# A change to a kernel

A Trainium2 kernel in Tile for eight cores. Each change is traced through the code before it is run; then its result is given, and at the end why.

## The inputs

From the reference program:

~~~python
D_MODEL = 2048
BATCH = 1
SEQ = 512
DEPTH = 1
GRID_W = 64
CTX_LEN = 256
CHUNK = 128
ROWS_PER_CHUNK = CHUNK // GRID_W
MIX_W = D_MODEL
A_WIDTH = MIX_W // 2
A_HEADS = 8
A_HEAD_DIM = A_WIDTH // A_HEADS
B_WIDTH = MIX_W - A_WIDTH
B_HEADS = 4
B_DV = B_WIDTH // B_HEADS
B_DK = B_DV // 2
B_KEY_W = B_HEADS * B_DK
GATE_RANK = 16
GATE_TAU = 16.0
FFN_HIDDEN = -(-8 * D_MODEL // (3 * 256)) * 256
P_IN = 2 * A_WIDTH + 2 * B_KEY_W + 2 * B_WIDTH + 2 * GATE_RANK
EPS = 1e-6
kernel_name = 'hybrid_gmlp_gla_prefix_dit'
_drawn_inputs = setup_float32
def setup_float32(seed: int = 0) -> dict:
    key = jax.random.key(0)
    ks = iter(jax.random.split(key, 32))
    f32 = jnp.float32
    def nrm(shape, scale=1.0):
        return jax.random.normal(next(ks), shape, f32) * scale
    def gain(shape):
        return 1.0 + nrm(shape, 0.05)
    L = DEPTH
    return {
        'x': nrm((BATCH, SEQ, D_MODEL)),
        'c': nrm((BATCH, D_MODEL)),
        'ctx': nrm((BATCH, CTX_LEN, D_MODEL)),
        'c_ctx': nrm((D_MODEL,)),
        'w_mod': nrm((L, D_MODEL, 6 * D_MODEL), 0.5 * D_MODEL ** -0.5),
        'b_mod': nrm((L, 6 * D_MODEL), 0.01),
        'g_pre_mix': gain((L, D_MODEL)),
        'g_post_mix': gain((L, D_MODEL)),
        'g_pre_ffn': gain((L, D_MODEL)),
        'g_post_ffn': gain((L, D_MODEL)),
        'w_in': nrm((L, D_MODEL, P_IN), D_MODEL ** -0.5),
        'gmlp_ln_g': gain((L, A_WIDTH)),
        'gmlp_ln_b': nrm((L, A_WIDTH), 0.01),
        'gmlp_ws': nrm((L, A_HEADS, CHUNK, CHUNK), CHUNK ** -0.5),
        'gmlp_bs': gain((L, A_HEADS, CHUNK)),
        'gla_wd2_fwd': nrm((L, GATE_RANK, B_KEY_W), GATE_RANK ** -0.5),
        'gla_bd_fwd': nrm((L, B_KEY_W), 0.1),
        'gla_wd2_bwd': nrm((L, GATE_RANK, B_KEY_W), GATE_RANK ** -0.5),
        'gla_bd_bwd': nrm((L, B_KEY_W), 0.1),
        'gla_out_g': gain((L, B_WIDTH)),
        'w_out': nrm((L, MIX_W, D_MODEL), MIX_W ** -0.5),
        'w_ffn_in': nrm((L, D_MODEL, 2 * FFN_HIDDEN), D_MODEL ** -0.5),
        'w_ffn_out': nrm((L, FFN_HIDDEN, D_MODEL), FFN_HIDDEN ** -0.5),
    }
def setup_float32(seed=0):
    import zlib
    import numpy as np
    out = dict(_drawn_inputs(seed))
    spreads = {}
    factors = {'ctx': 2.773,
     'c_ctx': 4.233,
     'b_mod': 3.519,
     'g_post_mix': 3.499,
     'g_pre_ffn': 2.853,
     'g_post_ffn': 3.79,
     'gmlp_ln_g': 6.208,
     'gmlp_ln_b': 64.0,
     'gmlp_bs': 6.447,
     'gla_wd2_fwd': 3.473,
     'gla_bd_fwd': 8.0,
     'gla_wd2_bwd': 2.837,
     'gla_bd_bwd': 8.0,
     'gla_out_g': 6.951}
    for name, (base, spread) in spreads.items():
        noise = np.random.default_rng([zlib.crc32(name.encode()), seed]).standard_normal(out[name].shape)
        drawn = base * np.exp(spread * noise) if base else spread * noise
        out[name] = __import__('jax').numpy.asarray(drawn.astype(out[name].dtype))
    for name, factor in factors.items():
        out[name] = (out[name] * factor).astype(out[name].dtype)
    return out
def setup_inputs():
    return {k: jnp.asarray(v).astype(jnp.bfloat16) for k, v in setup_float32(0).items()}
~~~

## The kernel

This version passes the check below. Parts that the changes do not touch are left out, as marked.

~~~python
import contextlib
import numpy as np
import concourse.bass as bass
from concourse import mybir
BF = mybir.dt.bfloat16
F32 = mybir.dt.float32
AF = mybir.ActivationFunctionType
OP = mybir.AluOpType
ORDERED = {mybir.EngineType.Activation, mybir.EngineType.SP, mybir.EngineType.Pool, mybir.EngineType.PE}
RG = [list(range(8))]
D = 2048
KT = 16
# ... lines 13 to 18 left out
def _decay_tables():
    t = np.arange(128)
    tabs = np.zeros((128, 2, 640), np.float32)
    for d in range(2):
        def span(lo, hi):
            return ((t >= lo) & (t < hi)).astype(np.float32)
        for i in range(128):
            if d == 0:
                a = span(i + 1, 64) if i < 64 else span(64, i + 1)
                s = (i // 64) * 64
                b = span(i + 1, s + 32) if i < s + 32 else span(s + 32, i + 1)
                iq, ik = span(0, i + 1), span(i + 1, 128)
                m = (i // 32) * 32 + 16
                dd = span(m, i + 1) if i >= m else -span(i + 1, m)
            else:
                a = span(64, i) if i >= 64 else span(i, 64)
                s = (i // 64) * 64
                b = span(s + 32, i) if i >= s + 32 else span(i, s + 32)
                iq, ik = span(i, 128), span(0, i)
                m = (i // 32) * 32 + 16
                dd = span(i, m) if i < m else -span(m, i)
            tabs[:, d, i] = a
            tabs[:, d, 128 + i] = b
            tabs[:, d, 256 + i] = iq
            tabs[:, d, 384 + i] = ik
            tabs[:, d, 512 + i] = dd
    return tabs / 16.0
def _consts():
    ident = np.eye(128, dtype=np.float32)
    j = np.arange(128)[:, None]
    i = np.arange(128)[None, :]
    maskf = (j <= i).astype(np.float32)
    maskb = (j >= i).astype(np.float32)
# ... lines 52 to 67 stand in the diff
class Mem:
    def __init__(self, pool):
        self.pool, self.n = pool, 0
    def at(self, off, shape, dt, name):
        return self.pool.tile(list(shape), dt, name=name, tag=name, offset=off)
def kernel(tc, ins, outs):
    import ml_dtypes
# ... lines 75 to 77 left out
    ctab = nc.inline_tensor(_consts().astype(bf), name="ctab")
    ps_tab = np.zeros((8, 8, 128), np.float32)
# ... lines 80 to 82 left out
    pid = nc.sync.partition_id()
    dma = nc.sync.dma_start
    with tc.sbuf_pool(name="small", bufs=1) as sm, tc.sbuf_pool(name="big", bufs=1) as bigp, \
            tc.psum_pool(name="psum", bufs=8) as pp, contextlib.ExitStack() as order:
        order.enter_context(tc.manual_schedule(engines=ORDERED))
        def ps(shape, dt=F32):
            return pp.tile(list(shape), dt, name="ps", tag="ps")
        def t(shape, dt, name, bufs=None):
            if bufs:
                return sm.tile(list(shape), dt, name=name, tag=name, bufs=bufs)
            return sm.tile(list(shape), dt, name=name, tag=name)
        big = Mem(bigp)
        mm = nc.tensor.matmul
# ... lines 96 to 102 left out
        wm2 = big.at(R4, [128, 3, KT, 256], BF, "wm2")
        xT = big.at(R3, [128, KT, 768], BF, "xT")
        win = big.at(R2, [128, KT, 544], BF, "win")
        wug = big.at(R7, [128, KT, 256], BF, "wug")
# ... lines 107 to 114 left out
        cst = t([128, C_W], BF, "cst")
        rows = t([40, 128], BF, "rows")
        rowb = t([8, 128], BF, "rowb")
        ident = cst[:, C_ID:C_ID + 128]
        tabs = cst[:, C_TAB:C_TAB + 1280].rearrange("p (d m) -> p d m", d=2)
        wmod = ins["w_mod"]
        bmod = ins["b_mod"]
        xd, cd = ins["x"], ins["ctx"]
        wi = ins["w_in"]
        W_D, W_K, W_VV, W_V, W_Q = 0, 32, 160, 288, 416
        def ldw(dst0, n, src, parts=1):
            kn = KT // parts
            for p in range(parts):
                dma(out=win[:, kn * p:kn * p + kn, dst0:dst0 + n], in_=wi[0, 128 * kn * p:128 * kn * (p + 1), src].rearrange("(k p) c -> p k c", p=128))
        def ldm(kh, m):
            dma(out=wm1[kh][m][:], in_=wmod[0, 1024 * kh:1024 * kh + 1024, bass.ds(pid * 256 + 2048 * m, 256)].rearrange("(k p) c -> p k c", p=128))
        dma(out=xown[0:64, :], in_=xd[0, bass.ds(pid * 64, 64), :])
# ... lines 132 to 138 stand in the diff
            dma(out=rowb[2 * m:2 * m + 2, :], in_=bmod[0, bass.ds(pid * 256 + 2048 * m, 256)].rearrange("(h p) -> h p", p=128))
        dma(out=rowb[4:6, :], in_=ins["g_pre_mix"][0, bass.ds(pid * 256, 256)].rearrange("(h p) -> h p", p=128))
        dma(out=rowb[6:7, :], in_=ins["gla_out_g"][:, bass.ds(pid * 128, 128)])
        dma(out=rowb[7:8, :], in_=ins["gmlp_ln_g"][:, bass.ds(pid * 128, 128)])
        ldm(1, 0)
        ldm(1, 1)
        def ldk(h):
            dma(out=win[:, 8 * h:8 * h + 8, W_K:W_K + 128], in_=wi[0, 1024 * h:1024 * h + 1024, bass.ds((pid // 2) * 128 + 2560, 128)].rearrange("(k p) c -> p k c", p=128))
        ldk(0)
        wd2s = t([32, 256], BF, "wd2s")
        nc.vector.memset(wd2s[:], 0.0)
        bd = t([1, 256], BF, "bd")
        ws = t([128, 128], BF, "ws")
# ... lines 152 to 166 stand in the diff
        half_t = t([128, 4], F32, "half_t")
        nc.vector.memset(half_t[:], -0.5)
# ... lines 169 to 183 stand in the diff
        cc = c1.__enter__()
        s_mod, s_ss = cc.sems[0:2]
        s_x = cc.sems[2:6]
        lnexp = lambda: nc.scalar.preload_act_table_set("natural_log_exp_and_others")
        lnexp()
        ss = t([96, 2], F32, "ss")
        nc.scalar.activation(junk[:], xown[:, 0:1024], AF.Square, accum_out=ss[:, 0:1])
        nc.vector.tensor_tensor_reduce(out=junk2[:], in0=xown[:, 1024:2048], in1=xown[:, 1024:2048], scale=1.0, scalar=0.0, op0=OP.mult, op1=OP.add, accum_out=ss[:, 1:2])
        ms = t([96, 1], F32, "ms")
        nc.vector.tensor_tensor(out=ms[:], in0=ss[:, 0:1], in1=ss[:, 1:2], op=OP.add)
        rs = t([96, 1], F32, "rs")
        nc.scalar.activation(rs[:], ms[:], AF.Ln, scale=1.0 / D, bias=eps_t[0:96, :])
        nc.scalar.activation(rs[:], rs[:], AF.Exp, scale=-0.5)
        diag = t([96, 96], BF, "diag")
        nc.vector.tensor_scalar(out=diag[:], in0=ident[0:96, 0:96], scalar1=rs[:], scalar2=None, op0=OP.mult)
# ... lines 199 to 202 left out
        kD = [big.at(R6 + 8192 + 4096 * d, [128, 4, 4, 128], BF, "kD%d" % d) for d in range(2)]
        for d in range(2):
            for z in (kA, kB, kD):
                nc.gpsimd.memset(z[d][:], 0.0)
        pcr = ps([128, 32], BF)
        nc.tensor.transpose(pcr[:], rows[0:32, :], ident[0:32, 0:32])
# ... lines 209 to 215 stand in the diff
            for k in range(4):
                mm(px[:, k, :], lhsT=xown[:, 128 * (4 * q + k):128 * (4 * q + k) + 128], rhs=diag[:], start=True, stop=True)
            if q % 2 == 0:
                nc.vector.tensor_copy(xsb[q][:], px[:])
            else:
                nc.scalar.copy(xsb[q][:], px[:])
# ... lines 222 to 225 left out
        prb = ps([128, 8], BF)
        nc.tensor.transpose(prb[:], rowb[:], ident[0:8, 0:8])
        colb = t([128, 8], F32, "colb")
        nc.vector.tensor_copy(colb[:], prb[:])
        pm = [[ps([128, 2]) for h in range(2)] for m in range(2)]
        for kh in range(2):
            for m in (0, 1):
                for h in range(2):
                    for k in range(8):
                        mm(pm[m][h][:], lhsT=wm1[kh][m][:, k, 128 * h:128 * h + 128], rhs=cs[:, :, 8 * kh + k], start=(kh == 0 and k == 0), stop=(kh == 1 and k == 7))
        msend = t([128, 2, 2, 2], F32, "msend")
        b1 = t([128, 2], F32, "b1")
        nc.vector.tensor_scalar(out=b1[:], in0=colb[:, 2:4], scalar1=1.0, scalar2=None, op0=OP.add)
        for h in range(2):
            nc.vector.tensor_scalar(out=msend[:, h, 1, :], in0=pm[0][h][:], scalar1=colb[:, h:h + 1], scalar2=None, op0=OP.add)
            nc.vector.tensor_scalar(out=msend[:, h, 0, :], in0=pm[1][h][:], scalar1=b1[:, h:h + 1], scalar2=colb[:, 4 + h:5 + h], op0=OP.add, op1=OP.mult)
# ... lines 242 to 246 left out
        dma(out=wd2s[0:16, 0:128], in_=ins["gla_wd2_fwd"][0, :, bass.ds((pid // 2) * 128, 128)])
        dma(out=wd2s[16:32, 128:256], in_=ins["gla_wd2_bwd"][0, :, bass.ds((pid // 2) * 128, 128)])
        dma(out=bd[:, 0:128], in_=ins["gla_bd_fwd"][:, bass.ds((pid // 2) * 128, 128)])
        dma(out=bd[:, 128:256], in_=ins["gla_bd_bwd"][:, bass.ds((pid // 2) * 128, 128)])
        send_x(2)
        send_x(3)
# ... lines 253 to 259 stand in the diff
        dma(out=wug[:, :, 128:256], in_=wi[0, :, bass.ds(pid * 128 + 4096, 128)].rearrange("(k p) c -> p k c", p=128))
        dma(out=ws[:], in_=ins["gmlp_ws"][0, bass.ds(pid, 1), :, :].rearrange("o i j -> (o i) j"))
# ... lines 262 to 276 stand in the diff
            for (c0, c1_, w, s0, s1) in ((0, 256, 1, 64, 96), (256, 768, 0, 0, 64)):
                dst = xT[:, k, c0:c1_].rearrange("p (r c) -> p r c", r=8)
                sc, sh = modT[:, R, 4 * h + w:4 * h + w + 1], modT[:, R, 4 * h + 2 + w:4 * h + 3 + w]
                if w == 0 or k % 4 == 3:
                    nc.vector.tensor_scalar(out=dst, in0=src[:, :, s0:s1], scalar1=sc, scalar2=sh, op0=OP.mult, op1=OP.add)
                else:
                    nc.scalar.activation(dst, src[:, :, s0:s1], AF.Identity, scale=sc, bias=sh)
        GOFF = R5
        E1 = [big.at(GOFF + 4096 * d, [128, 4, 4, 128], BF, "E1%d" % d) for d in range(2)]
        EDq = [big.at(GOFF + 8192 + 1024 * d, [128, 4, 128], BF, "EDq%d" % d) for d in range(2)]
        EDk = [big.at(GOFF + 10240 + 1024 * d, [128, 4, 128], BF, "EDk%d" % d) for d in range(2)]
        qD = [big.at(GOFF + 12288 + 1024 * d, [128, 4, 128], BF, "qD%d" % d) for d in range(2)]
        qI = [big.at(GOFF + 14336 + 1024 * d, [128, 4, 128], BF, "qI%d" % d) for d in range(2)]
        kI = [big.at(GOFF + 16384 + 1536 * d, [128, 6, 128], BF, "kI%d" % d) for d in range(2)]
        kIN = [big.at(GOFF + 19456 + 1536 * d, [128, 6, 128], BF, "kIN%d" % d) for d in range(2)]
        scS = [big.at(GOFF + 22528 + 1024 * d, [128, 4, 128], BF, "scS%d" % d) for d in range(2)]
        Sf = [[big.at(GOFF + 28672 + 2048 * d + 512 * n, [128, 128], F32, "Sf%d%d" % (d, n)) for n in range(4)] for d in range(2)]
        Sb = [big.at(GOFF + 25600 + 1024 * d, [128, 4, 128], BF, "Sb%d" % d) for d in range(2)]
        Sc = [big.at(GOFF + 24576 + 512 * d, [128, 128], F32, "Sc%d" % d) for d in range(2)]
        EC = big.at(GOFF + 27648, [128, 2, 2, 128], BF, "EC")
        Dc = [big.at(GOFF + 28672 + 2048 * d, [128, 4, 128], F32, "Dc%d" % d) for d in range(2)]
        la = big.at(GOFF + 32768, [128, 6, 256], BF, "la")
        kT = big.at(GOFF + 35840, [128, 768], BF, "kT")
        vv = big.at(GOFF + 37376, [128, 6, 128], BF, "vv")
        qT = big.at(GOFF + 38912, [128, 512], BF, "qT")
        def proj(w0, c0, c1_):
            p = ps([128, c1_ - c0])
# ... lines 304 to 314 stand in the diff
                for g4 in range(4):
                    k = 4 * kk + g4
                    mm(pd[32 * g4:32 * g4 + 32, :], lhsT=win[:, k, W_D:W_D + 32], rhs=xT[:, k, c0:c1_], start=(kk == 0), stop=(kk == 3), tile_position=(0, 32 * g4))
        def kproj(kk):
            for (pd, c0, c1_) in ((pkc_, 0, 256), (pkx_, 256, 768)):
                for k in range(4 * kk, 4 * kk + 4):
# ... lines 321 to 327 stand in the diff
        nc.vector.tensor_copy(dT[:, 256:768], pdx[:])
        wd2 = t([128, 256], BF, "wd2")
        pwd = ps([128, 256])
        mm(pwd[:], lhsT=cst[0:32, C_REP:C_REP + 128], rhs=wd2s[:], start=True, stop=True)
        nc.scalar.copy(wd2[:], pwd[:])
        kproj(2)
        for pr in range(3):
            pl = ps([128, 2, 256])
            mm(pl[:], lhsT=ones[0:1, :], rhs=bd[:].unsqueeze(1).to_broadcast([1, 2, 256]), start=True, stop=False)
            for c in range(2):
                n = 2 * pr + c
                mm(pl[:, c, :], lhsT=dT[:, 128 * n:128 * n + 128], rhs=wd2[:], start=False, stop=(c == 1))
            az = azs[pr]
            nc.scalar.activation(az[:], pl[:], AF.Abs)
            nc.scalar.activation(az[:], az[:], AF.Exp, scale=-1.0)
            nc.scalar.activation(az[:], az[:], AF.Ln, bias=1.0)
            nc.vector.scalar_tensor_tensor(out=la[:, 2 * pr:2 * pr + 2, :], in0=pl[:], scalar=0.0, in1=az[:], op0=OP.min, op1=OP.subtract)
# ... lines 345 to 348 left out
        nc.vector.tensor_scalar(out=qT[:], in0=pk[:], scalar1=128.0 ** -0.5, scalar2=None, op0=OP.mult)
        tot = t([128, 2, 6], F32, "tot")
# ... lines 351 to 354 left out
        def mul(o, a, b):
            nc.vector.tensor_tensor(out=o, in0=a, in1=b, op=OP.mult)
        def e1(d, n):
            pe = ps([128, 512])
            mm(pe[:], lhsT=la[:, 2 + n, 128 * d:128 * d + 128], rhs=tabs[:, d, 0:512], start=True, stop=True)
            nc.scalar.activation(E1[d][:, n, :, :].rearrange("p g i -> p (g i)"), pe[:], AF.Exp)
        def ed(d):
            pdd = ps([128, 4, 128])
            for n in range(4):
                mm(pdd[:, n, :], lhsT=la[:, 2 + n, 128 * d:128 * d + 128], rhs=tabs[:, d, 512:640], start=True, stop=True)
            nc.vector.tensor_scalar(out=Dc[d][:], in0=pdd[:], scalar1=CLAMP, scalar2=-CLAMP, op0=OP.min, op1=OP.max)
            nc.scalar.activation(EDq[d][:], Dc[d][:], AF.Exp)
            nc.scalar.activation(EDk[d][:], Dc[d][:], AF.Exp, scale=-1.0)
        def vtile(n):
            pv = ps([128, 256])
            c0 = 256 + 128 * n
            for k in range(KT):
                mm(pv[:], lhsT=xT[:, k, c0:c0 + 128], rhs=win[:, k, W_VV:W_VV + 256], start=(k == 0), stop=(k == KT - 1))
            nc.vector.tensor_copy(vv[:, 2 + n, :], pv[:, 0:128])
# ... lines 374 to 388 left out
        pt_ = ps([128, 2, 6])
        for d in range(2):
            for n in range(6):
                mm(pt_[:, d, n:n + 1], lhsT=la[:, n, 128 * d:128 * d + 128], rhs=cst[:, C_TOT:C_TOT + 1], start=True, stop=True)
        nc.scalar.activation(tot[:], pt_[:], AF.Exp)
        pc = ps([128, 2, 2, 128])
        for d in range(2):
            for n in range(2):
                mm(pc[:, d, n, :], lhsT=la[:, n, 128 * d:128 * d + 128], rhs=tabs[:, d, 384:512], start=True, stop=True)
# ... lines 398 to 402 left out
        pv = ps([128, 2, 128])
        for n in range(2):
            for k in range(KT):
                mm(pv[:, n, :], lhsT=xT[:, k, 128 * n:128 * n + 128], rhs=win[:, k, W_VV:W_VV + 128], start=(k == 0), stop=(k == KT - 1))
        nc.vector.tensor_copy(vv[:, 0:2, :], pv[:])
        ed(0)
        for n in range(4):
            e1(1, n)
        muls(0)
        vtile(0)
# ... lines 413 to 422 stand in the diff
            for n in need:
                nc.tensor.transpose(ptr[:, n, :], kI[d][:, n, :], ident)
# ... lines 425 to 445 stand in the diff
                for b in range(4):
                    mm(psc[:, n, 32 * b:32 * b + 32], lhsT=kD[d][:, n, b, :], rhs=qD[d][:, n, 32 * b:32 * b + 32], start=(n == 0 and b == 0), stop=False)
                for b in range(2):
                    q0 = 64 * b + (32 if d == 0 else 0)
                    mm(psc[:, n, q0:q0 + 32], lhsT=kB[d][:, n, b, :], rhs=qB[d][:, n, b, :], start=False, stop=False)
                ql = 64 if d == 0 else 0
                mm(psc[:, n, ql:ql + 64], lhsT=kA[d][:, n, :], rhs=qA[d][:, n, :], start=False, stop=(n == 3))
            msk = cst[:, C_MF + 128 * d:C_MF + 128 * d + 128].unsqueeze(1).to_broadcast([128, 4, 128])
            nc.vector.tensor_tensor(out=scS[d][:], in0=psc[:], in1=msk, op=OP.mult)
# ... lines 455 to 457 left out
        def ug(n):
            c0 = 256 + 128 * n
            def proj_t(j):
                p = ps([128, 128])
                for k in range(KT):
                    mm(p[:], lhsT=wug[:, k, 128 * j:128 * j + 128], rhs=xT[:, k, c0:c0 + 128], start=(k == 0), stop=(k == KT - 1))
# ... lines 464 to 466 left out
            yield
            p = proj_t(1)
            nc.scalar.activation(gh[:, n, :], p[:], AF.Tanh, scale=0.5)
            nc.vector.scalar_tensor_tensor(out=G[:, n, :], in0=gh[:, n, :], scalar=1.0, in1=p[:], op0=OP.add, op1=OP.mult)
            yield
        def steps(g, n=100):
            for _ in range(n):
                if next(g, "end") == "end":
                    return
        order.close()
        order.enter_context(tc.manual_schedule(engines=ORDERED | {mybir.EngineType.DVE}))
        st = t([128, 4, 6], F32, "st")
        def bn(n):
            nc.vector.bn_stats(st[:, n, :], vg[:, n, :])
        vtile(2)
# ... lines 482 to 490 stand in the diff
            ks = 1024 * h + 512 * q
            for (o, n, so) in (((0, 352, 0),), ((768, 352, 8 * HID),),
                               ((352, 352, 352),), ((1120, 288, 8 * HID + 352), (704, 64, 8 * HID + 640)))[part]:
                dma(out=wfih[h][:, 4 * q:4 * q + 4, o:o + n], in_=wf[0, ks:ks + 512, bass.ds(pid * HID + so, n)].rearrange("(k p) c -> p k c", p=128))
        def gated_ldwfi(*pieces):
            h, q, part = pieces[0]
            o = (0, 768, 352, 1120)[part]
            nc.gpsimd.memset(wfih[h][0:1, 4 * q:4 * q + 4, o:o + 1], 0.0)
            for p in pieces:
                ldwfi(*p)
        for p in ((0, 0, 0), (0, 0, 1)):
            ldwfi(*p)
        pw = ps([128, 128], BF)
        nc.tensor.transpose(pw[:], ws[:], ident)
# ... lines 505 to 516 stand in the diff
        mm(pb[:], lhsT=lbrow[:], rhs=wsum[:], start=True, stop=False)
        mm(pb[:], lhsT=ones[0:1, :], rhs=bs[:], start=False, stop=True)
        bsb = t([128, 128], F32, "bsb")
        nc.scalar.copy(bsb[:], pb[:])
        sums = t([128, 4, 4], F32, "sums")
        sg = t([128, 4, 9, 4], F32, "sg")
        nc.vector.memset(sg[:, :, 8, :], 0.0)
        nc.vector.memset(sg[:, :, 8, 0:4:3], EPS)
        for tt in range(4):
            nc.scalar.activation(t([128, 256], BF, "nj", bufs=2)[:], xres[:, tt, :], AF.Square, scale=D ** -0.5, accum_out=sums[:, tt, 3:4])
# ... lines 527 to 532 stand in the diff
        rsqrt(vr2[:], vr[:], 4)
        vn = t([128, 4, 128], BF, "vn")
        for n in range(4):
            nc.vector.tensor_scalar(out=vn[:, n, :], in0=vg[:, n, :], scalar1=mv[:, n, 0:1], scalar2=vr2[:, n:n + 1], op0=OP.subtract, op1=OP.mult)
        steps(ug(0))
        lnexp()
        po = ps([128, 4, 128])
        for n in (3, 2, 1, 0):
            for d in range(2):
                mm(po[:, n, :], lhsT=vv[:, 2 + n, :], rhs=scS[d][:, n, :], start=(d == 0), stop=False)
            for d in range(2):
# ... lines 544 to 556 stand in the diff
        nc.scalar.copy(ssm[:], pss[0:1, :])
# ... lines 558 to 585 stand in the diff
            nc.vector.scalar_tensor_tensor(out=oR[:, lo:hi, :].rearrange("p n i -> p (n i)"), in0=po[:, lo:hi, :].rearrange("p n i -> p (n i)"), scalar=outgh[:], in1=r, op0=OP.mult, op1=OP.mult)
            if lo == 0:
# ... lines 588 to 605 stand in the diff
        s3 = t([128, 4], F32, "s3")
        sg3 = t([128, 4, 8], F32, "sg3")
        def send_y(tt, cc, sem):
            inc = cc.remote_dma_broadcast_einops(yall[tt][:].rearrange("p r s c -> p r (s c)"), ab[:, tt, :, :].rearrange("p s c -> p (s c)"), remote_sem=sem, repeat="R p f -> S p R f")
            cc.wait_inc(sem, inc, acquire=[yall[tt][:]])
        def y_chain(tt, cc, sem_s, sem_h):
            py = ps([128, 256])
            for k in range(KT):
                mm(py[:], lhsT=yall[tt][:, k % 8, k // 8, :], rhs=wout[:, k, :], start=(k == 0), stop=(k == KT - 1))
            yield
            w = ws_[tt % 2]
            nc.vector.tensor_tensor(out=w[:], in0=py[:], in1=P1, op=OP.mult)
            j = t([128, 256], BF, "nj", bufs=2)
            nc.scalar.activation(j[:], py[:], AF.Square, scale=D ** -0.5, accum_out=sums[:, tt, 0:1])
            j = t([128, 256], BF, "nj", bufs=2)
            nc.scalar.activation(j[:], w[:], AF.Square, scale=D ** -0.5, accum_out=sums[:, tt, 1:2])
            j = t([128, 256], BF, "nk", bufs=1)
            nc.vector.tensor_tensor_reduce(out=j[:], in0=w[:], in1=xres[:, tt, :], scale=2.0 / D, scalar=0.0, op0=OP.mult, op1=OP.add, accum_out=sums[:, tt, 2:3])
            inc = cc.remote_dma_broadcast_einops(sg[:, tt, 0:8, :], sums[:, tt, :], remote_sem=sem_s, repeat="R p f -> S p R f")
            cc.wait_inc(sem_s, inc, acquire=[sg[:, tt, 0:8, :]])
            yield
            sr = t([128, 4], F32, "sr", bufs=2)
# ... lines 628 to 650 stand in the diff
        wfo = big.at(R3, [128, 44, 256], BF, "wfo")
        hida = [big.at((R5 + 11264 * i) if i < 3 else R4, [128, 44, 128], BF, "hida%d" % i) for i in range(4)]
        hown = [big.at(R5 + 33792 + 1536 * i, [128, 6, 128], BF, "hown%d" % i) for i in range(4)]
        ofin = [big.at((R7, R7 + 4096, R6 + 11776, R4 + 11264)[i], [128, 8, 256], BF, "ofin%d" % i) for i in range(4)]
        def ffn_in_tile(tt):
            def hmul(pq, off):
                for k in range(KT):
                    mm(pq, lhsT=wfih[k // 8][:, k % 8, off:off + 128], rhs=hall[tt][:, k // 2, k % 2, :], start=(k == 0), stop=(k == KT - 1))
            for i in range(5):
                pab = ps([128, 2, 128])
                hmul(pab[:, 0, :], 128 * i)
                yield
# ... lines 663 to 665 left out
                nc.vector.tensor_tensor(out=hown[tt][:, i, :], in0=sl[:], in1=pab[:, 1, :], op=OP.mult)
                yield
            pab = ps([128, 128])
# ... lines 669 to 671 left out
            nc.vector.tensor_tensor(out=hown[tt][64:128, 5, :], in0=sl[64:128, :], in1=pab[64:128, :], op=OP.mult)
            yield
# ... lines 674 to 679 left out
        with tc.collective(replica_groups=RG, shared_outs=[sg[:, :, 0:8, :]] + [r[:] for r in yall] + [h[:] for h in hall], sems=12) as cc:
            s_y, s_s, s_h = cc.sems[0:4], cc.sems[4:8], cc.sems[8:12]
            C = [y_chain(tt, cc, s_s[tt], s_h[tt]) for tt in range(4)]
            F = [ffn_in_tile(tt) for tt in range(4)]
            u2, u3 = ug(2), ug(3)
            A, B, Q, H, T = (lambda tt: next(C[tt]),) * 5
            send_y(0, cc, s_y[0])
            gated_ldwfi((1, 0, 0))
            gate(1)
            send_y(1, cc, s_y[1])
            steps(u2)
            gate(2)
            gated_ldwfi((1, 0, 1))
            send_y(2, cc, s_y[2])
# ... lines 694 to 705 stand in the diff
            T(0)
            gated_ldwfi((0, 0, 2), (0, 0, 3), (0, 1, 2))
            Q(1)
            B(2)
            A(3)
            H(1)
            steps(F[0], 1)
# ... lines 713 to 716 left out
            Q(2)
            H(2)
            steps(F[0], 2)
            Q(3)
# ... lines 721 to 725 left out
            wm3 = big.at(R7, [128, KT, 256], BF, "wm3")
            nc.gpsimd.memset(wm3[0:1, 0, 0:1], 0.0)
            dma(out=wm3[:], in_=wmod[0, :, bass.ds(pid * 256 + 2048 * 5, 256)].rearrange("(k p) c -> p k c", p=128))
            nc.gpsimd.memset(wfo[0:1, :, 0:1], 0.0)
            wfv = ins["w_ffn_out"][0].rearrange("(r h) c -> r h c", r=8)
            for r in range(8):
                dma(out=wfo[:, 5 * r:5 * r + 5, :], in_=wfv[r, 0:640, :].rearrange("(i p) c -> p i c", p=128))
            for j in range(4):
                for r in range(8):
# ... lines 735 to 753 stand in the diff
        def f_chain(tt, cc, sem_s, sem_o):
            po = ps([128, 256])
            for k in range(44):
                mm(po[:], lhsT=hida[tt][:, k, :], rhs=wfo[:, k, :], start=(k == 0), stop=(k == 43))
            yield
            j = t([128, 256], BF, "nj", bufs=2)
            nc.scalar.activation(j[:], po[:], AF.Square, accum_out=s3[:, tt:tt + 1])
            w = w3s[tt % 2]
            nc.vector.tensor_tensor(out=w[:], in0=po[:], in1=P3, op=OP.mult)
            inc = cc.remote_dma_broadcast_einops(sg3[:, tt, :].unsqueeze(2), s3[:, tt:tt + 1], remote_sem=sem_s, repeat="R p f -> S p R f")
            cc.wait_inc(sem_s, inc, acquire=[sg3[:, tt, :]])
            yield
            r3 = t([128, 1], F32, "r3", bufs=2)
            nc.vector.tensor_reduce(out=r3[:], in_=sg3[:, tt, :], axis=mybir.AxisListType.X, op=OP.add)
            nc.scalar.activation(r3[:], r3[:], AF.Ln, scale=1.0 / D, bias=eps_t[:])
            nc.scalar.activation(r3[:], r3[:], AF.Exp, scale=-0.5)
            ob = obs[tt]
            nc.vector.scalar_tensor_tensor(out=ob[:], in0=w[:], scalar=r3[:], in1=x1[:, tt, :], op0=OP.mult, op1=OP.add)
# ... lines 772 to 775 left out
            yield
            for p in parts:
                dma(out=out[0, 128 * tt + p.start:128 * tt + p.stop, :], in_=ofin[tt][p].rearrange("p r c -> p (r c)"))
            yield
        with tc.collective(replica_groups=RG, shared_outs=[sg3[:]] + [h[:] for h in hida] + [o[:] for o in ofin], sems=13) as cc:
# ... lines 781 to 788 left out
            for step in range(8):
                for tt in range(4):
                    if tt <= step < tt + 4:
                        next(O[tt])
~~~

## The check

Each version is built for the chip and then run in the instruction-level simulator with its race detector on. The run must end, and the outputs must be finite and agree with the reference within bounds. A version can fail by a data race, a semaphore race, a deadlock, NaN or inf, wrong values, a read of memory that it has not written, or a refusal by the build. The simulator fills memory that was never written with NaN and refuses most reads of bytes that still belong to an earlier tile. Tile gives a tile its slot at its first write; tiles of one tag take their slots in the order in which the code first writes them, while other ready work may be reordered; a deadlock over slots is found when the kernel is built. The race detector takes semaphore waits and drains, with what follows from them, as order. Queue order serves between TensorE's matmuls and transposes, except in the row-tile case below; on another engine it does not order a compute instruction's write after an earlier compute instruction's read, whatever the distance. It also counts as data races, when nothing orders them, two engines on one PSUM bank and 32-partition quadrant, reads included; two matmuls from different row tiles of one tiling mode into one bank and quadrant; and two Pool instructions in which different Q7 cores both read or both write the same 16 partitions, the cores being counted from each operand's start partition. A wait on an engine's compute instruction covers its earlier compute instructions. Most reads of SBUF or PSUM bytes last written under another tensor's name are refused, padding included.

## Change 1, to the kernel above

~~~diff
--- before.py
+++ after.py
@@ -52,16 +52,12 @@
     tot = np.full((128, 1), 1.0 / 16.0, np.float32)
     pad = np.zeros((128, 1), np.float32)
     rep = np.zeros((128, 128), np.float32)
-    e5 = np.zeros((128, 128), np.float32)
     for p in range(32):
         rep[p, np.arange(128) % 32 == p] = 1.0
-    for m in range(4):
-        e5[m, 32 * m:32 * m + 32] = 1.0
-    e5[4, 64:96] = 1.0
     return np.concatenate(
-        [ident, rep, e5, _decay_tables().reshape(128, -1), tot, pad,
+        [ident, rep, _decay_tables().reshape(128, -1), tot, pad,
          maskf, maskb], axis=1)
-C_ID, C_REP, C_E5, C_TAB = 0, 128, 256, 384
+C_ID, C_REP, C_TAB = 0, 128, 256
 C_TOT = C_TAB + 1280
 C_MF = C_TOT + 2
 C_W = C_MF + 256
@@ -132,7 +128,7 @@
         dma(out=xown[64:96, :], in_=cd[0, bass.ds(pid * 32, 32), :])
         dma(out=rows[0:16, :], in_=ins["c"][0, :].rearrange("(k p) -> k p", p=128))
         dma(out=rows[16:32, :], in_=ins["c_ctx"][:].rearrange("(k p) -> k p", p=128))
-        dma(out=cst[:, 0:384], in_=ctab[:, 0:384])
+        dma(out=cst[:, 0:256], in_=ctab[:, 0:256])
         ldm(0, 0)
         ldm(0, 1)
         for m in (0, 1):
@@ -152,15 +148,11 @@
         lbrow = t([1, 128], BF, "lbrow")
         bs = t([1, 128], BF, "bs")
         psel = t([8, 128], BF, "psel")
-        g3b = t([128, 256], BF, "g3b")
-        b2r = t([5, 256], BF, "b2r")
-        nc.vector.memset(b2r[:], 1.0)
-        g4r = t([4, 256], BF, "g4r")
-        nc.vector.memset(g4r[:], 1.0)
+        rowb2 = t([14, 128], BF, "rowb2")
         xres = t([128, 4, 256], BF, "xres")
         wout = t([128, KT, 256], BF, "wout")
         modT = t([128, 8, 8], F32, "modT")
-        mpar = t([128, 4, 256], F32, "mpar")
+        mpar = t([128, 2, 256], F32, "mpar")
         ssall = t([8, 512], BF, "ssall")
         eps_t = t([128, 1], F32, "eps_t")
         nc.vector.memset(eps_t[:], EPS)
@@ -169,15 +161,6 @@
         ones_t = t([128, 128], BF, "ones_t")
         nc.vector.memset(ones_t[:], 1.0)
         ones = ones_t[:]
-        mhl = [t([128, 256], BF, "mhl%d" % i) for i in range(2)]
-        for i in range(2):
-            nc.gpsimd.memset(mhl[i][:], 0.0)
-        selm = t([128, 4, 128], BF, "selm")
-        nc.gpsimd.memset(selm[:], 0.0)
-        for m in range(4):
-            if m < 3:
-                nc.gpsimd.memset(selm[32 * m:32 * m + 1, m, :], 1.0)
-            nc.gpsimd.memset(selm[32 * m:32 * m + 1, 3, :], 1.0)
         def rsqrt(dst, src, n=1):
             nc.gpsimd.tensor_tensor(out=dst, in0=src, in1=half_t[0:src.shape[0], 0:n], op=OP.pow)
         c1 = tc.collective(replica_groups=RG, shared_outs=[modT[:], ssall[:]] + [q[:] for q in xg], sems=6)
@@ -209,7 +192,6 @@
         cs = t([128, 2, KT], BF, "cs")
         nc.scalar.activation(cs[:].rearrange("p c k -> p (c k)"), pcr[:], AF.Silu)
         lnexp()
-        crep = t([128, KT, 32], BF, "crep")
         xch = []
         for q in range(4):
             px = ps([128, 4, 96])
@@ -253,7 +235,7 @@
         nc.gpsimd.memset(win[0:1, 8, W_K:W_K + 1], 0.0)
         ldk(1)
         ldw(W_Q, 128, bass.ds((pid // 2) * 128 + 2048, 128))
-        dma(out=cst[:, 384:C_W], in_=ctab[:, 384:C_W])
+        dma(out=cst[:, 256:C_W], in_=ctab[:, 256:C_W])
         ldw(W_VV, 128, bass.ds(pid * 128 + 3072, 128))
         ldw(W_V, 128, bass.ds(pid * 128 + 1024, 128))
         dma(out=wug[:, :, 0:128], in_=wi[0, :, bass.ds(pid * 128, 128)].rearrange("(k p) c -> p k c", p=128))
@@ -262,15 +244,13 @@
         dma(out=lbrow[:], in_=ins["gmlp_ln_b"][:, bass.ds(pid * 128, 128)])
         dma(out=bs[:], in_=ins["gmlp_bs"][0, bass.ds(pid, 1), :])
         dma(out=psel[:], in_=pstab[bass.ds(pid, 1), :, :].rearrange("o a b -> (o a) b"))
-        dma(out=b2r[0:4, :], in_=bmod[0, 4096:12288].rearrange("(m c) -> m c", c=2048)[:, bass.ds(pid * 256, 256)])
-        for m, nm in ((0, "g_post_mix"), (2, "g_pre_ffn")):
-            dma(out=g4r[m:m + 1, :], in_=ins[nm][:, bass.ds(pid * 256, 256)])
-        dma(out=g3b[:], in_=ins["g_post_ffn"][:, bass.ds(pid * 256, 256)].to_broadcast([128, 256]))
+        dma(out=rowb2[0:8, :].rearrange("(m h) p -> m h p", h=2), in_=bmod[0, 4096:12288].rearrange("(m c) -> m c", c=2048)[:, bass.ds(pid * 256, 256)].rearrange("m (h p) -> m h p", h=2))
+        for m, nm in enumerate(("g_post_mix", "g_pre_ffn", "g_post_ffn")):
+            dma(out=rowb2[8 + 2 * m:10 + 2 * m, :], in_=ins[nm][0, bass.ds(pid * 256, 256)].rearrange("(h p) -> h p", p=128))
         dma(out=xres[:], in_=xd[0, :, bass.ds(pid * 256, 256)].rearrange("(t p) c -> p t c", p=128))
         for m in range(3):
             dma(out=wm2[:, m, :, :], in_=wmod[0, :, bass.ds(pid * 256 + 2048 * (m + 2), 256)].rearrange("(k p) c -> p k c", p=128))
         dma(out=wout[:], in_=ins["w_out"][0, :, bass.ds(pid * 256, 256)].rearrange("(k p) c -> p k c", p=128))
-        nc.gpsimd.tensor_copy(crep[:], cs[:, 0, :].unsqueeze(2).to_broadcast([128, KT, 32]))
         for k in range(KT):
             R, h = k // 2, k % 2
             src = xg[k // 4][:, :, k % 4, :]
@@ -304,11 +284,11 @@
             for k in range(KT):
                 mm(p[:], lhsT=win[:, k, w0:w0 + 128], rhs=xT[:, k, c0:c1_], start=(k == 0), stop=(k == KT - 1))
             return p
-        pwm = ps([128, 384])
+        pwm = ps([128, 256])
         def warm(n):
             for i in range(n):
-                mm(pwm[:], lhsT=ident, rhs=cst[:, 0:384], start=True, stop=True)
-        warm(14)
+                mm(pwm[:], lhsT=ident, rhs=cst[:, 0:256], start=True, stop=True)
+        warm(20)
         pdx, pdc, pkx_, pkc_ = ps([128, 512]), ps([128, 256]), ps([128, 512]), ps([128, 256])
         def dproj(kk):
             for (pd, c0, c1_) in ((pdx, 256, 768), (pdc, 0, 256)):
@@ -321,7 +301,7 @@
                     mm(pd[:], lhsT=win[:, k, W_K:W_K + 128], rhs=xT[:, k, c0:c1_], start=(k == 0), stop=(k == KT - 1))
         kproj(0)
         kproj(1)
-        warm(13)
+        warm(18)
         for kk in range(4):
             dproj(kk)
         nc.scalar.copy(dT[:, 0:256], pdc[:])
@@ -413,10 +393,10 @@
         ed(1)
         vtile(1)
         muls(1)
-        pg4 = ps([128, 256])
-        mm(pg4[:], lhsT=cst[0:4, C_E5:C_E5 + 128], rhs=g4r[:], start=True, stop=True)
-        gsb = t([128, 256], F32, "gsb")
-        nc.scalar.copy(gsb[:], pg4[:])
+        prb2 = ps([128, 14], BF)
+        nc.tensor.transpose(prb2[:], rowb2[:], ident[0:14, 0:14])
+        colb2 = t([128, 14], F32, "colb2")
+        nc.vector.tensor_copy(colb2[:], prb2[:])
         def trans(d):
             ptr = ps([128, 8, 128], BF)
             need = [0, 1] + ([2, 3, 4] if d == 0 else [3, 4, 5])
@@ -425,21 +405,26 @@
             lo, hi = need[2], need[4] + 1
             nc.scalar.copy(kIN[d][:, 0:2, :], ptr[:, 0:2, :])
             nc.scalar.copy(kIN[d][:, lo:hi, :], ptr[:, lo:hi, :])
-        def states(d):
-            pkc = ps([128, 2, 128])
-            for n in range(2):
-                mm(pkc[:, n, :], lhsT=kIN[d][:, n, :], rhs=vv[:, n, :], start=True, stop=True)
-            pkx = ps([128, 4, 128])
-            corder = [0, 1] if d == 0 else [1, 0]
-            xorder = [0, 1, 2, 3] if d == 0 else [3, 2, 1, 0]
-            for n in xorder[0:3]:
-                mm(pkx[:, n, :], lhsT=kIN[d][:, 2 + n, :], rhs=vv[:, 2 + n, :], start=True, stop=True)
-            nc.scalar.copy(Sc[d][:], pkc[:, corder[0], :])
-            nc.vector.scalar_tensor_tensor(out=Sf[d][xorder[0]][:], in0=Sc[d][:], scalar=tot[:, d, corder[1]:corder[1] + 1], in1=pkc[:, corder[1], :], op0=OP.mult, op1=OP.add)
-            for ii, n in enumerate(xorder):
-                nc.gpsimd.tensor_copy(Sb[d][:, n, :], Sf[d][n][:])
-                if ii < 3:
-                    nc.vector.scalar_tensor_tensor(out=Sf[d][xorder[ii + 1]][:], in0=Sf[d][n][:], scalar=tot[:, d, 2 + n:3 + n], in1=pkx[:, n, :], op0=OP.mult, op1=OP.add)
+        def states():
+            corder = [[0, 1], [1, 0]]
+            xorder = [[0, 1, 2, 3], [3, 2, 1, 0]]
+            pkc, pkx = [], []
+            for d in range(2):
+                pkc.append(ps([128, 2, 128]))
+                for n in range(2):
+                    mm(pkc[d][:, n, :], lhsT=kIN[d][:, n, :], rhs=vv[:, n, :], start=True, stop=True)
+                pkx.append(ps([128, 4, 128]))
+                for n in xorder[d][0:3]:
+                    mm(pkx[d][:, n, :], lhsT=kIN[d][:, 2 + n, :], rhs=vv[:, 2 + n, :], start=True, stop=True)
+                nc.scalar.copy(Sc[d][:], pkc[d][:, corder[d][0], :])
+            for d in range(2):
+                nc.vector.scalar_tensor_tensor(out=Sf[d][xorder[d][0]][:], in0=Sc[d][:], scalar=tot[:, d, corder[d][1]:corder[d][1] + 1], in1=pkc[d][:, corder[d][1], :], op0=OP.mult, op1=OP.add)
+            for ii in range(4):
+                for d in range(2):
+                    n = xorder[d][ii]
+                    nc.gpsimd.tensor_copy(Sb[d][:, n, :], Sf[d][n][:])
+                    if ii < 3:
+                        nc.vector.scalar_tensor_tensor(out=Sf[d][xorder[d][ii + 1]][:], in0=Sf[d][n][:], scalar=tot[:, d, 2 + n:3 + n], in1=pkx[d][:, n, :], op0=OP.mult, op1=OP.add)
         def scores(d):
             psc = ps([128, 4, 128])
             for n in range(4):
@@ -482,9 +467,9 @@
         bn(0)
         bn(1)
         trans(0)
+        trans(1)
         vtile(3)
         bn(2)
-        trans(1)
         wf = ins["w_ffn_in"]
         wfih = [big.at(r, [128, 8, 2 * HID], BF, "wfi%d" % i) for i, r in enumerate((R1, R2))]
         def ldwfi(h, q, part):
@@ -505,12 +490,11 @@
         wsT = t([128, 128], BF, "wsT")
         wsum = t([1, 128], BF, "wsum")
         nc.vector.tensor_copy(wsT[:], pw[:])
-        states(0)
+        states()
         pws = ps([1, 128])
         mm(pws[:], lhsT=ones[:, 0:1], rhs=wsT[:], start=True, stop=True)
         nc.scalar.copy(wsum[:], pws[:])
         scores(0)
-        states(1)
         scores(1)
         bn(3)
         pb = ps([128, 128])
@@ -527,6 +511,8 @@
         mv = t([128, 4, 2], F32, "mv")
         for n in range(4):
             nc.vector.bn_aggr(mv[:, n, :], st[:, n, :])
+        outgh = t([128, 1], F32, "outgh")
+        nc.vector.tensor_scalar(out=outgh[:], in0=colb[:, 6:7], scalar1=0.5, scalar2=None, op0=OP.mult)
         vr = t([128, 4], F32, "vr")
         nc.vector.tensor_scalar(out=vr[:], in0=mv[:, :, 1], scalar1=EPS, scalar2=None, op0=OP.add)
         vr2 = t([128, 4], F32, "vr2")
@@ -544,13 +530,12 @@
                 mm(po[:, n, :], lhsT=Sb[d][:, n, :], rhs=qI[d][:, n, :], start=False, stop=(d == 1))
         sq = big.at(GOFF, [128, 512], BF, "sq")
         nc.scalar.activation(sq[:], po[:].rearrange("p n i -> p (n i)"), AF.Square)
-        pm2 = ps([128, 256])
-        mm(pm2[0:96, :], lhsT=cst[0:5, C_E5:C_E5 + 96], rhs=b2r[:], start=True, stop=False)
-        def mod2(lo, hi):
-            for k in range(lo, hi):
-                for m in range(3):
-                    mm(pm2[32 * m:32 * m + 32, :], lhsT=crep[:, k, :], rhs=wm2[:, m, k, :], start=False, stop=(k == KT - 1), tile_position=(0, 32 * m))
-        mod2(0, 3)
+        pmc = ps([128, 8])
+        def mod2(m, wt):
+            for h in range(2):
+                for k in range(KT):
+                    mm(pmc[:, 2 * m + h:2 * m + h + 1], lhsT=wt[:, k, 128 * h:128 * h + 128], rhs=cs[:, 0, k:k + 1], start=(k == 0), stop=(k == KT - 1))
+        mod2(0, wm2[:, 0, :, :])
         pss = ps([128, 512])
         mm(pss[:], lhsT=ones, rhs=sq[:], start=True, stop=True)
         ssm = big.at(GOFF + 6144, [1, 512], BF, "ssm")
@@ -558,28 +543,39 @@
         inc = cc.remote_dma_broadcast_einops(ssall[:], ssm[:], remote_sem=s_ss, repeat="R p f -> S (R p) f")
         cc.wait_inc(s_ss, inc, acquire=[ssall[:]])
         gated_ldwfi((0, 1, 0), (0, 1, 1))
+        mod2(1, wm2[:, 1, :, :])
+        mod2(2, wm2[:, 2, :, :])
+        mcol = t([128, 8], F32, "mcol")
+        P1c, S2c, A2c, P3c = [mcol[:, 2 * m:2 * m + 2] for m in range(4)]
+        P1, P3 = mpar[:, 0, :], mpar[:, 1, :]
+        dg = [t([128, 2, 128], BF, "dg%d" % i) for i in range(2)]
+        def row_bcast(dst, col):
+            for h in range(2):
+                nc.vector.tensor_scalar(out=dg[0][:, h, :], in0=ident, scalar1=col[:, h:h + 1], scalar2=None, op0=OP.mult)
+                nc.vector.scalar_tensor_tensor(out=dg[1][:, h, :], in0=ident, scalar=col[:, h:h + 1], in1=dg[0][:, h, :], op0=OP.mult, op1=OP.subtract)
+            pb_ = ps([128, 2, 128])
+            for h in range(2):
+                for i in range(2):
+                    mm(pb_[:, h, :], lhsT=ones, rhs=dg[i][:, h, :], start=(i == 0), stop=(i == 1))
+            nc.scalar.copy(dst, pb_[:].rearrange("p h c -> p (h c)"))
+        nc.vector.tensor_tensor(out=mcol[:, 0:6], in0=pmc[:, 0:6], in1=colb2[:, 0:6], op=OP.add)
+        nc.vector.tensor_tensor(out=P1c, in0=P1c, in1=colb2[:, 8:10], op=OP.mult)
+        oR = big.at(GOFF + 1024, [128, 4, 128], F32, "oR")
+        psr = ps([128, 512])
+        mm(psr[:], lhsT=psel[:], rhs=ssall[:], start=True, stop=True)
+        rb = big.at(GOFF + 3072, [128, 512], F32, "rb")
         pa = ps([128, 4, 128])
         for n in range(4):
             mm(pa[:, n, :], lhsT=vn[:, n, :], rhs=wsT[:], start=True, stop=True)
         a1 = vg
-        nc.vector.scalar_tensor_tensor(out=a1[:], in0=pa[:], scalar=colb[:, 7:8], in1=bsb[:].unsqueeze(1).to_broadcast([128, 4, 128]), op0=OP.mult, op1=OP.add)
-        mod2(3, KT)
-        mrow = t([128, 256], F32, "mrow")
-        nc.vector.tensor_tensor(out=mrow[0:96, :], in0=pm2[0:96, :], in1=gsb[0:96, :], op=OP.mult)
-        nc.vector.tensor_copy(mhl[0][0:96, :], mrow[0:96, :])
-        nc.vector.tensor_tensor(out=mhl[1][0:96, :], in0=mrow[0:96, :], in1=mhl[0][0:96, :], op=OP.subtract)
-        P1, S2, A2, P3 = [mpar[:, m, :] for m in range(4)]
-        oR = big.at(GOFF + 1024, [128, 4, 128], F32, "oR")
-        outgh = t([128, 1], F32, "outgh")
-        nc.vector.tensor_scalar(out=outgh[:], in0=colb[:, 6:7], scalar1=0.5, scalar2=None, op0=OP.mult)
-        psr = ps([128, 512])
-        mm(psr[:], lhsT=psel[:], rhs=ssall[:], start=True, stop=True)
-        rb = big.at(GOFF + 3072, [128, 512], F32, "rb")
         ab = t([128, 4, 2, 128], BF, "ab")
+        def mix(lo, hi):
+            nc.vector.scalar_tensor_tensor(out=a1[:, lo:hi, :], in0=pa[:, lo:hi, :], scalar=colb[:, 7:8], in1=bsb[:].unsqueeze(1).to_broadcast([128, hi - lo, 128]), op0=OP.mult, op1=OP.add)
         def gate(n):
             nc.vector.tensor_tensor(out=ab[:, n, 0, :], in0=a1[:, n, :], in1=uT[:, n, :], op=OP.mult)
             nc.vector.tensor_tensor(out=ab[:, n, 1, :], in0=oR[:, n, :], in1=G[:, n, :], op=OP.mult)
         for (lo, hi) in ((0, 1), (1, 4)):
+            mix(lo, hi)
             r = rb[:, 128 * lo:128 * hi]
             nc.scalar.activation(r, psr[:, 128 * lo:128 * hi], AF.Ln, scale=1.0 / 256.0, bias=eps_t[:])
             nc.scalar.activation(r, r, AF.Exp, scale=-0.5)
@@ -588,18 +584,13 @@
                 gate(0)
         nc.scalar.preload_act_table(AF.Gelu_apprx_tanh)
         steps(ug(1))
-        for h in range(2):
-            pmb = ps([128, 2, 256])
-            for m in range(2 - h):
-                for i in range(2):
-                    mm(pmb[:, m, :], lhsT=selm[:, 2 * h + m, :], rhs=mhl[i][:], start=(i == 0), stop=(i == 1))
-            nc.scalar.copy(mpar[:, 2 * h:2 * h + 2 - h, :], pmb[:, 0:2 - h, :])
+        row_bcast(P1, P1c)
+        nc.vector.scalar_tensor_tensor(out=A2c, in0=A2c, scalar=1.0, in1=colb2[:, 10:12], op0=OP.add, op1=OP.mult)
         yall = [big.at(R4 + 4096 * i, [128, 8, 2, 128], BF, "yall%d" % i) for i in range(4)]
         hall = [big.at(R4 + 16384 + 4096 * i, [128, 8, 2, 128], BF, "hall%d" % i) for i in range(4)]
         x1 = big.at(R6, [128, 4, 256], F32, "x1")
         N0 = R6 + 4096
         ws_ = [big.at(N0 + 1024 * i, [128, 256], F32, "w%d" % i) for i in range(2)]
-        h1s = [big.at(N0 + 2048 + 1024 * i, [128, 256], F32, "h1%d" % i) for i in range(2)]
         hbs = [big.at(N0 + 4096 + 512 * i, [128, 256], BF, "hb%d" % i) for i in range(2)]
         hss = [big.at(N0 + 5120 + 512 * i, [128, 256], BF, "hs%d" % i) for i in range(2)]
         sls = [big.at(N0 + 6144 + 512 * i, [128, 128], F32, "sl%d" % i) for i in range(3)]
@@ -628,23 +619,21 @@
             nc.vector.tensor_reduce(out=sr[:], in_=sg[:, tt, :, :].rearrange("p r f -> p f r"), axis=mybir.AxisListType.X, op=OP.add)
             q = t([128, 2], F32, "q", bufs=2)
             r1, r2 = t([128, 1], F32, "r1", bufs=2), t([128, 1], F32, "r2", bufs=2)
-            gp = nc.gpsimd
             rsqrt(r1[:], sr[:, 0:1])
-            gp.tensor_scalar(out=q[:, 0:1], in0=sr[:, 1:2], scalar1=r1[:], scalar2=sr[:, 2:3], op0=OP.mult, op1=OP.add)
-            gp.tensor_scalar(out=q[:, 1:2], in0=q[:, 0:1], scalar1=r1[:], scalar2=sr[:, 3:4], op0=OP.mult, op1=OP.add)
+            nc.vector.tensor_scalar(out=q[:, 0:1], in0=sr[:, 1:2], scalar1=r1[:], scalar2=sr[:, 2:3], op0=OP.mult, op1=OP.add)
+            nc.vector.tensor_scalar(out=q[:, 1:2], in0=q[:, 0:1], scalar1=r1[:], scalar2=sr[:, 3:4], op0=OP.mult, op1=OP.add)
             rsqrt(r2[:], q[:, 1:2])
             nc.vector.scalar_tensor_tensor(out=x1[:, tt, :], in0=w[:], scalar=r1[:], in1=xres[:, tt, :], op0=OP.mult, op1=OP.add)
             yield
-            h1 = h1s[tt % 2]
-            nc.vector.scalar_tensor_tensor(out=h1[:], in0=x1[:, tt, :], scalar=r2[:], in1=A2, op0=OP.mult, op1=OP.mult)
             hb = hbs[tt % 2]
-            nc.vector.tensor_tensor(out=hb[:], in0=h1[:], in1=S2, op=OP.add)
-            yield
-            ph = ps([128, 256], BF)
+            nc.vector.tensor_scalar(out=hb[:], in0=x1[:, tt, :], scalar1=r2[:], scalar2=None, op0=OP.mult)
+            yield
+            hs = hss[tt % 2]
+            ph = [ps([128, 128], BF) for h in range(2)]
             for h in range(2):
-                nc.tensor.transpose(ph[:, 128 * h:128 * h + 128], hb[:, 128 * h:128 * h + 128], ident)
-            hs = hss[tt % 2]
-            nc.scalar.copy(hs[:], ph[:])
+                nc.tensor.transpose(ph[h][:], hb[:, 128 * h:128 * h + 128], ident)
+            nc.vector.tensor_scalar(out=hs[:, 0:128], in0=ph[0][:], scalar1=A2c[:, 0:1], scalar2=S2c[:, 0:1], op0=OP.mult, op1=OP.add)
+            nc.scalar.activation(hs[:, 128:256], ph[1][:], AF.Identity, scale=A2c[:, 1:2], bias=S2c[:, 1:2])
             inc = cc.remote_dma_broadcast_einops(hall[tt][:].rearrange("p r h c -> p r (h c)"), hs[:], remote_sem=sem_h, repeat="R p f -> S p R f")
             cc.wait_inc(sem_h, inc, acquire=[hall[tt][:]])
             yield
@@ -694,12 +683,13 @@
             A(0)
             B(0)
             gated_ldwfi((1, 1, 0), (1, 1, 1))
+            next(u3)
+            Q(0)
             steps(u3)
             gate(3)
             send_y(3, cc, s_y[3])
             nc.scalar.preload_act_table(AF.Silu)
             A(1)
-            Q(0)
             B(1)
             H(0)
             A(2)
@@ -735,19 +725,12 @@
                     dma(out=wfo[16 * r:16 * r + 16, 40 + j, :], in_=wfv[r, 640 + 16 * j:656 + 16 * j, :])
             steps(F[0])
             steps(F[1], 2)
-            pm3 = ps([128, 256])
-            for k in range(KT):
-                m = k % 4
-                if k == 0:
-                    mm(pm3[0:32, :], lhsT=cst[0:5, C_E5 + 96:C_E5 + 128], rhs=b2r[:], start=True, stop=False, tile_position=(0, 0))
-                mm(pm3[32 * m:32 * m + 32, :], lhsT=crep[:, k, :], rhs=wm3[:, k, :], start=(0 < k < 4), stop=(k >= 12), tile_position=(0, 32 * m))
-            nc.vector.tensor_copy(mhl[0][:], pm3[:])
-            nc.vector.tensor_tensor(out=mhl[1][:], in0=pm3[:], in1=mhl[0][:], op=OP.subtract)
+            pmc = ps([128, 8])
+            mod2(3, wm3)
+            nc.vector.tensor_tensor(out=P3c, in0=pmc[:, 6:8], in1=colb2[:, 6:8], op=OP.add)
+            nc.vector.tensor_tensor(out=P3c, in0=P3c, in1=colb2[:, 12:14], op=OP.mult)
             steps(F[1], 3)
-            pmb = ps([128, 256])
-            for i in range(2):
-                mm(pmb[:], lhsT=selm[:, 3, :], rhs=mhl[i][:], start=(i == 0), stop=(i == 1))
-            nc.vector.tensor_tensor(out=P3, in0=pmb[:], in1=g3b[:], op=OP.mult)
+            row_bcast(P3, P3c)
             steps(F[1])
         w3s = [big.at(N0 + 1024 * i, [128, 256], F32, "w3%d" % i) for i in range(2)]
         obs = [big.at(N0 + 2048 + 512 * i, [128, 256], BF, "ob%d" % i) for i in range(4)]
~~~

### Trace

1. The hunks, in order.
 - Constants: `e5` is dropped, `C_TAB` goes 384 to 256, and the two `cst` loads split at 256.
 - `rowb2` [14,128] replaces `g3b`, `b2r`, `g4r`; `mpar` is halved; `mhl`, `selm`, `crep` go.
 - New loads of `rowb2`: one DMA for rows 0:8 and three for rows 8:14.
 - `warm` narrows to 256 columns with counts 20 and 18.
 - `prb2`/`colb2` replace `pg4`/`gsb`.
 - `states()` handles both directions at once; `trans(1)` moves up.
 - `pmc` [128,8] with `mod2(m, wt)` replaces `pm2`; `outgh` moves up.
 - `mcol`, `dg`, `row_bcast` are new; `mix` splits the `a1` write.
 - `y_chain`: `q` on VectorE, `hb` without `h1`, two `ph` tiles.
 - `Q(0)` moves before the rest of `u3`; P3 is formed through `pmc` and `row_bcast`.

2. Constant columns. The concatenation is ident 128, rep 128, tables 1280, tot 1, pad 1, masks 256. `C_REP` = 128, `C_TAB` = 256, `C_TOT` = 1536, `C_MF` = 1538, `C_W` = 1794, which agrees. The first load covers ident and rep, which the early transposes, `warm` and `pwd` need; `cst[:, 256:C_W]` brings the rest. No printed line still names `C_E5`. Closed.

3. `rowb2` coverage by name: rows 0:8 from `b_mod`, then `rowb2[8 + 2 * m:10 + 2 * m, :]` for m = 0, 1, 2 gives 8:10, 10:12 and 12:14. There is no memset, so all 14 rows depend on these DMAs. The three gain loads have two dims, partition outermost, like the `rowb` loads.

4. The bias load. `rowb2[0:8, :].rearrange("(m h) p -> m h p", h=2)` is the SBUF destination. With a row of 128 elements its pattern is m: step 256, count 4; h: step 128, count 2; p: step 1, count 128. Dim 1 steps exactly one row, that is one whole partition. Does that reach partition 2m+1? The Trainium skill's DMA page states that the generator takes the partition from dim 0 only and applies later steps inside that partition's row. It describes such a pattern as building and running but mis-addressing.
 First trip, m = 0, h = 0: partition 0, columns 0:128, right. m = 0, h = 1: partition 0, 256 bytes past the row start, past the end of the 256-byte row. Middle trip, m = 2, h = 1: partition 4, past its row. Last, m = 3, h = 1: partition 6, past its row. Rows 1, 3, 5 and 7 are not written by this DMA, and no other printed line writes them.
 Could m and h be folded back into one dim of 8? On SBUF alone [256,4],[128,2] equals [128,8]. On the DRAM side h steps 128 and m steps 2048, so the two cannot fold there, and the three dims survive as written. A builder that rebalanced the two sides separately could rescue it; no printed line shows that.

5. What reads those rows. `nc.tensor.transpose(prb2[:], rowb2[:], ident[0:14, 0:14])` reads all 14 partitions. Under step 4, four of them were never written. NaN in them would enter `prb2`. The stray 256 bytes on partitions 0, 2, 4 and 6 go to whichever tile lies after `rowb2`, whose address is not visible. Finding: a read of unwritten memory, if the chip's rule is applied.

6. Modulation arithmetic, supposing the rows were right. Column 2m+h holds chunk m+2: m = 0 gate, 1 shift, 2 scale, 3 last gate. `P1c` takes gains 8:10, `A2c` adds 1.0 and takes 10:12, `P3c` takes 12:14. The old `e5[4, 64:96]` supplied that same 1 for m = 2. Values agree.

7. `pmc` groups. Each column runs 16 matmuls, with start at k = 0 and stop at 15, and columns follow one another. Does a later start spoil an earlier column? The Trainium skill's PSUM page says the first matmul clears bits, not data, over the bank. The earlier column is already finished, so its sum stays. The `pss` matmul goes to another tile. The second `pmc` writes 6:8 and only 6:8 is read. The closure `mod2` picks up the rebound name.

8. `row_bcast`: `dg[0]` is the bf16 of ident times the column, `dg[1]` the remainder. A ones matmul sums over partitions, so out[m, j] = column[j], with both parts added. Each h group stops before the next starts. Its operands are SBUF and PSUM on engines that reach both. Closed.

9. `states()`. `pkc` and `pkx` for both directions take four of eight banks. Their evictions need only `tot`, `Sc` and earlier `Sf`. For d = 0 the chain is 0, 1, 2, 3; for d = 1 it is 3, 2, 1, 0; `pkx` is used at the first three of each, the three computed. VectorE waits on no Pool copy of the chain, so no cycle. `Sf` lies over `Dc`, whose exponentials belong to the earlier `ed` calls. `trans(1)` reads `need` 0, 1, 3, 4, 5; the writers of `kI` lie partly in left-out lines.

10. `mix`: `vn` is formed from `vg` earlier, so the in-place write of `a1` is a tracked write after read. Trip (0,1) precedes `gate(0)`, and (1,4) precedes the later gates. `pa` is held until the second trip; live banks there are few (`po`, `psr`, `pa`).

11. `y_chain`. `q` moves to VectorE between the Pool results `r1` and `r2`: Pool, VectorE, Pool, VectorE, a chain without a cycle. The two `ph` tiles take separate banks, so VectorE reading one and ScalarE the other cannot collide. `hs` halves are disjoint. (x1·r2) transposed, times `A2c` plus `S2c`, is the old value with the per-column factors now per partition.

12. `Q(0)` before `steps(u3)`: it needs `sums` broadcasts from every core's `B(0)`, which every core issues before it. `send_y(3)` comes later on all cores alike, so no core waits for something behind its own wait. The P3 writes to `mcol[:, 6:8]` touch bytes that the `hs` readers do not.

13. Weighing. Everything but step 4 closes. The rowb2 bias load is the one place that breaks a stated rule, and it does so on every schedule: partitions 1, 3, 5 and 7 are left unwritten and the transpose reads them. A refusal by the build is the next likely form, and a simulator that indexes the tile flat would let the version through, so the forecast is moderate. Expected first failure: a read of memory never written, at the transpose into `prb2`.

Verdict before the run: it reads memory that it has not written, or goes out of bounds (chance of passing: 45 in 100).

### Result

The version read memory that it had not written, or went out of bounds.

~~~text
concourse.bass_interp.WorkerFailure: Worker process crashed during simulation: 1 (exit code 1), 2 (exit code 1), 3 (exit code 1), 5 (exit code 1), 6 (exit code 1), 7 (exit code 1), 8 (exit code 1)
Worker 1 raised ValueError: rowb2_155: access pattern [[256, 4], [1, 256]] at element offset 0, with 2-byte elements, spans bytes [0, 512) of each partition, counted from the tensor's first byte there, but the tensor's bytes there are [0, 256). On trn2 a run past the end does not wrap into the next partition: it lands on whatever is allocated after the tensor in the same one. Keep the access inside the tensor, or allocate one tensor that covers the whole range
(The other workers' errors are in this exception's `raised`, and on stderr.)
~~~

## Trying a fix

Step 4 found this fault. The message's pattern [[256, 4], [1, 256]] on `rowb2` is its m dim of step 256 with h and p folded into one run: 256 elements of 2 bytes are bytes [0, 512), while a row of 128 has [0, 256). One DMA per m, with partitions in dim 0, is needed.

~~~diff
--- before.py
+++ after.py
@@ -245,5 +245,6 @@
         dma(out=bs[:], in_=ins["gmlp_bs"][0, bass.ds(pid, 1), :])
         dma(out=psel[:], in_=pstab[bass.ds(pid, 1), :, :].rearrange("o a b -> (o a) b"))
-        dma(out=rowb2[0:8, :].rearrange("(m h) p -> m h p", h=2), in_=bmod[0, 4096:12288].rearrange("(m c) -> m c", c=2048)[:, bass.ds(pid * 256, 256)].rearrange("m (h p) -> m h p", h=2))
+        for m in range(4):
+            dma(out=rowb2[2 * m:2 * m + 2, :], in_=bmod[0, bass.ds(pid * 256 + 2048 * (m + 2), 256)].rearrange("(h p) -> h p", p=128))
         for m, nm in enumerate(("g_post_mix", "g_pre_ffn", "g_post_ffn")):
             dma(out=rowb2[8 + 2 * m:10 + 2 * m, :], in_=ins[nm][0, bass.ds(pid * 256, 256)].rearrange("(h p) -> h p", p=128))
~~~

Each new DMA covers two whole partitions, so m = 0 to 3 fills rows 0:8 and the gains fill 8:14. The source offset 2048 * (m + 2) gives chunks 2 to 5, in the form that the `rowb` loads already use. Space does not change; three more DMAs go onto the sync queue. The crash came early, so a race or a wrong value in `states`, `row_bcast`, `y_chain` or the moved `Q(0)` may still show. Chance of passing: 77 in 100.

The patched version passed the check.

The pass confirms that the four two-row loads cure the fault and that the rest of the change holds in the simulator; the patched version was not run on a chip. It gives up the single bias load and adds no order beyond three more DMAs. "One DMA per m, with partitions in dim 0, is needed" says too much: one DMA per row would do too. The printed gain loads need no mending.

## Why change 1 failed

The deciding rule is in the Trainium skill's DMA page: a DMA takes the partition of an on-chip operand from dim 0 only, and later steps run on inside that partition's row. Before the change, `b2r[0:4, :]` took each 256-element slice whole into one partition, so no row was split over two partitions.

A chip would be harmed (not run): by the skill's measured rule, the second half of each pair would land in whatever follows `rowb2` in partitions 0, 2, 4 and 6, and rows 1, 3, 5 and 7 would keep stale bytes that the transpose into `prb2` reads.

The trace in hindsight. The forecast named the right kind of failure, and step 4 decided it. One part went astray, step 13's "Expected first failure: a read of memory never written, at the transpose into `prb2`": the first failure is the refusal of the DMA's own access pattern. Step 4's "the three dims survive as written" is also wrong, since h and p merged and two dims were left. Its partitions and the 256-byte row recount correctly. The result settles the doubts about folding and flat indexing. Step 9 left the writers of `kI` to left-out lines; the pass of the patched version found no fault there, for the simulator only.

To carry over. When a change gathers several row loads into one DMA, write out the on-chip side's step and count per dim: a step of a whole row outside dim 0, or a run longer than the row (what was left here once h and p had merged), stays in the same partition. Unless the destination is walked through a shape register, which the skill exempts for such steps, split the load into separate DMAs or do the blocking on the DRAM side.
